# A change to a kernel

A Trainium2 kernel in raw Bass. Each change is traced through the code before it is run; then its result is given, and at the end why.

## The inputs

From the reference program:

~~~python
D_MODEL = 1024
BATCH = 1
SEQ = 256
DEPTH = 1
GRID_W = 64
CTX_LEN = 256
D_MIX = D_MODEL
RET_DIM = 64
RET_WIDTH = D_MIX // 2
RET_HEADS = RET_WIDTH // RET_DIM
RWKV_DIM = 64
RWKV_WIDTH = D_MIX - RET_WIDTH
RWKV_HEADS = RWKV_WIDTH // RWKV_DIM
DECAY_LORA = 64
ICLR_LORA = 64
GATE_LORA = 128
CHUNK = 128
CONV_W = 3
N_EXPERTS = 16
EC_CAPACITY = 2
D_EXPERT = D_MODEL
ROPE_BASE = 10000.0
NORM_EPS = 1e-6
RWKV_GN_EPS = 64e-5
RET_COLS = 5 * RET_WIDTH
RWKV_SPLITS = (RWKV_WIDTH, RWKV_WIDTH, RWKV_WIDTH, DECAY_LORA, DECAY_LORA, ICLR_LORA, GATE_LORA, GATE_LORA)
RWKV_COLS = sum(RWKV_SPLITS)
D_IN = RET_COLS + RWKV_COLS
DEPTH_2 = 2
HEAD_DIM = 64
N_MIXERS = 4
GROUP_WIDTH = D_MODEL // N_MIXERS
N_HEADS = GROUP_WIDTH // HEAD_DIM
ROPE_THETA = 10000.0
EPS = 1e-6
Q_BLOCK = 128
NEG_INF = -1e30
NSA_CMP_LEN = 32
NSA_CMP_STRIDE = 16
NSA_SLC_LEN = 64
NSA_TOP_N = 16
NSA_WINDOW = 512
NSA_FORCED_LOCAL = 2
DIFF_HALF = HEAD_DIM // 2
MLSTM_CHUNK = 64
MLSTM_CONV = 4
def setup_inputs(seed=0):
    out = dict(first_inputs(seed))
    for name, value in second_inputs(seed + 1).items():
        if name != "x":
            out[name + "_2"] = value
    return out
def setup_inputs(seed=0):
    import zlib
    import numpy as np
    out = dict(_drawn_inputs(seed))
    spreads = {}
    factors = {'rwkv_lnx_b': 5.495,
     'diff_norm_2': 5.199,
     'mlstm_conv_b_2': 4.265,
     'mlstm_norm_2': 7.881,
     'norm_ffn_2': 3.16,
     'nsa_cmp_pos_2': 3.262}
    for name, (base, spread) in spreads.items():
        noise = np.random.default_rng([zlib.crc32(name.encode()), seed]).standard_normal(out[name].shape)
        drawn = base * np.exp(spread * noise) if base else spread * noise
        out[name] = jnp.asarray(drawn.astype(out[name].dtype))
    for name, factor in factors.items():
        out[name] = (out[name] * factor).astype(out[name].dtype)
    return out
~~~

## The kernel

This version passes the check below. Parts that the changes do not touch are left out, as marked.

~~~python
from contextlib import ExitStack
import numpy as np
import concourse.bass as bass
from concourse import mybir
ALU = mybir.AluOpType
ACT = mybir.ActivationFunctionType
AX = mybir.AxisListType.X
F32 = mybir.dt.float32
P = 128
D = 1024
T = 256
# ... lines 12 to 18 stand in the diff
HD = 64
C = 64
EPS = 1e-6
GN_EPS = 64e-5
NEG = -1e30
NE = 16
CAP = 2 * T // NE
STREAM = (
# ... lines 27 to 30 left out
    + [("w_moe", i) for i in range(6 * NE)]
)
FF = 2816
NFT = FF // P
# ... lines 35 to 40 left out
class Arena:
    def __init__(self, nc, words):
        self.t = nc.alloc_sbuf_tensor("arena", [P, words], F32)
        self.low, self.high = 0, words
    def view(self, at, shape):
        n = int(np.prod(shape))
        v = self.t[:, at:at + n]
        names = "abcd"[:len(shape)]
        if len(shape) > 1:
            v = v.rearrange(f"p ({' '.join(names)}) -> p {' '.join(names)}",
                            **{names[i]: shape[i] for i in range(len(shape))})
        return v
    def keep(self, *shape):
        at = self.low
        self.low += int(np.prod(shape))
        assert self.low <= self.high, (self.low, self.high)
        return self.view(at, shape)
    def temp(self, *shape):
        self.high -= int(np.prod(shape))
        assert self.low <= self.high, (self.low, self.high)
        return self.view(self.high, shape)
class WeightStream:
    def __init__(self, nc, arrays):
        self.arrays = arrays
        self.ring = nc.alloc_sbuf_tensor("weight_ring", [P, NB, SLOT], F32)
        self.landed = [nc.alloc_semaphore(f"weights_landed_{i}") for i in range(NB + NX)]
        self.used = nc.alloc_semaphore("weight_slot_used")
        self.loaded = 0
# ... lines 69 to 74 stand in the diff
        turns = NB + NX
        place = []
        for n in range(len(STREAM)):
            if n < first:
                place.append(n % NB)
            elif n < end:
                at = (n - first) % turns
                place.append((first + at) % NB if at < NB else at)
            else:
                place.append((first + n - end) % NB)
        self.place = place
        self.before = [max((m for m in range(n) if place[m] == place[n]), default=-1) for n in range(len(STREAM))]
# ... lines 87 to 92 stand in the diff
            self.loaded = n + 1
            if n in self.early:
                continue
            if self.before[n] >= 0:
                sp.wait_ge(self.used, self.before[n] + 1)
            name, i = STREAM[n]
            sp.dma_start(self.slot(n), self.arrays[name][i]).then_inc(self.landed[self.place[n]], 16)
    def load_early(self, sp, n):
        assert self.before[n] < 0 and self.place[n] >= NB
        name, i = STREAM[n]
        sp.dma_start(self.slot(n), self.arrays[name][i]).then_inc(self.landed[self.place[n]], 16)
        self.early.add(n)
    def load_ahead(self, sp, n):
        self.reads_to += n
        self.load_to(sp, self.reads_to + NB)
    def await_landed(self, engine, n):
        engine.wait_ge(self.landed[self.place[n]], 16 * self.count[n])
    def take(self, pe):
        n = self.read
        pe.wait_ge(self.landed[self.place[n]], 16 * self.count[n])
# ... lines 113 to 125 left out
def partial_modulation(nc, K, bank, cond, w, used):
    for k in range(KT):
        j = k % 4
        last = nc.tensor.matmul(bank[32 * j:32 * j + 32], cond[:, k, :], w[:, k, :], start=(k < 4), stop=(k >= 4),
                                tile_position=(0, 32 * j), skip_group_check=True)
        if k == 4 and used is not None:
            last.then_inc(used, 1)
    return last
def partial_columns(nc, K, bank, w, used):
    for k in range(KT):
        s = k % 4
        last = nc.tensor.matmul(bank[32 * s:32 * s + 32], K.silu[:, k:k + 1].broadcast_to([P, 32]), w[:, k, :],
                                start=(k < 4), stop=(k >= 4), tile_position=(0, 32 * s), skip_group_check=True)
        if k == 4 and used is not None:
            last.then_inc(used, 1)
    return last
def modulate_and_norm(nc, K):
    A, W = K.A, K.W
    top = A.high
    x_ctx, x_lat = A.temp(TT, D), A.temp(TT, D)
    h = A.temp(2 * TT, D)
    cT = A.temp(KT * 2)
    cond = A.temp(KT, 32)
    part = A.temp(2, 512)
# ... lines 150 to 158 left out
    with nc.cleanup_on_exit():
# ... lines 160 to 168 left out
        with nc.Block() as block:
            @block.sync
            def _(sp):
# ... lines 172 to 175 left out
                sp.dma_start(brow[0:1, :], K.dram["b_mod"][:, 0:2 * D]).then_inc(in_rows, 16)
# ... lines 177 to 188 left out
            def _(pe):
# ... lines 190 to 193 left out
                def partial(c, w, used):
                    if c >= 2:
                        pe.wait_ge(part_kept, c - 1)
                    partial_modulation(nc, K, K.ps[:, c % 2, :], cond, w, used).then_inc(part_made, 1)
# ... lines 198 to 210 left out
                def half_projection(b):
                    for k in range(4):
                        last = nc.tensor.matmul(K.ps[:, 4 + b, 0:T], K.first_projection[:, k, P * b:P * b + P], K.hT[:, k, T:2 * T],
                                                start=(k == 0), stop=False, skip_group_check=True)
                        if b == 0 and k == 0:
                            last.then_inc(W.used, 1)
# ... lines 217 to 255 left out
            def _(act):
                def keep_part(c):
# ... lines 258 to 260 left out
                    nc.scalar.activation(part[:, c % 2, :], K.ps[:, c % 2, :], ACT.Copy).then_inc(part_kept, 1)
# ... lines 262 to 287 left out
            def _(dve):
# ... lines 289 to 312 left out
                nc.vector.tensor_scalar(ms, sumsq, 1.0 / D, EPS, ALU.mult, ALU.add).then_inc(ms_ready, 1)
# ... lines 314 to 334 left out
    A.high = top
def project_and_retain(nc, K):
    A, W = K.A, K.W
    low, high = A.low, A.high
# ... lines 339 to 362 left out
    with nc.cleanup_on_exit():
# ... lines 364 to 372 left out
        with nc.Block() as block:
# ... lines 374 to 386 left out
            def _(pe):
                slot = [0, K.first_projection]
                def product(job, bank, ks=range(KT)):
# ... lines 390 to 394 left out
                    for k in ks:
# ... lines 396 to 404 left out
                        if k == 0 and fresh:
                            last.then_inc(W.used, 3 if s == 1 else 1)
# ... lines 407 to 427 left out
                def scores(b):
# ... lines 429 to 431 left out
                    for i in range(2):
                        rows = slice(HD * i, HD * i + HD)
# ... lines 434 to 508 left out
                nc.tensor.nop().then_inc(W.used, 1)
# ... lines 510 to 630 left out
    A.low, A.high = low, high
def project_and_prepare(nc, K):
    A, W = K.A, K.W
    NS = T // C
    K.rwkv_low = A.low
    K.w0, K.w2, K.a2 = A.keep(H), A.keep(512), A.keep(512)
    K.g2 = A.keep(2, 512)
    K.vecs = A.keep(4, 4)
    K.dup_vecs = A.keep(2, H)
    K.masks = A.keep(6, C)
    K.pair_masks = A.keep(2, 2 * C)
    K.reset = A.keep(2, T)
    K.stateT = A.keep(H, HD)
    K.twice = A.keep(P)
    K.fold = K.twice[:, 0:HD]
    K.gn_eps = A.keep(1)
    K.dup_low = A.low
    da, dbk, tot = K.da, K.dbk, K.tot = A.keep(H, T), A.keep(H, NS, 2 * C), A.keep(4, H)
    K.dr = K.prod = None
# ... lines 650 to 662 left out
    with nc.cleanup_on_exit():
# ... lines 664 to 672 left out
        with nc.Block() as block:
# ... lines 674 to 691 left out
            def _(pe):
                slot = [None]
                def job(n):
# ... lines 695 to 700 left out
                    for k in range(KT):
# ... lines 702 to 706 left out
                        if k == 0 and n == 4:
                            last.then_inc(W.used, 1)
                    last.then_inc(projected, 1)
                def gate(p):
# ... lines 711 to 720 left out
                def double(p):
# ... lines 722 to 727 left out
                    place = lambda i, q, rows: K.ps[rows, 2 + 2 * i + q // 2, T * (q % 2):T * (q % 2) + T]
# ... lines 729 to 777 left out
                nc.tensor.nop().then_inc(W.used, 1)
# ... lines 779 to 891 left out
    A.high = top
    A.high += KT * 2 * T
def rwkv_prepare_stage(nc, K, s):
    A = K.A
    lat = s == LAT
    NS = T // C
    K.dup_low = A.low
    K.dar = A.keep(2, H, T)
    K.da, K.dr = K.dar[:, 0], K.dar[:, 1]
    K.dbk = A.keep(H, NS, 2 * C)
    K.prod_low = A.low
    K.prod = A.keep(4, T) if lat else None
    K.tot = A.keep(4, H)
    top = A.high
    if lat:
        sig, biases, gain = A.temp(KT), A.temp(2 * KT), A.temp(KT)
        part = [K.dr[:, 4 + 2 * c:6 + 2 * c, :].rearrange("p a t -> p (a t)") for c in range(2)]
# ... lines 909 to 921 left out
    with nc.cleanup_on_exit():
# ... lines 923 to 936 left out
        with nc.Block() as block:
# ... lines 938 to 955 left out
            def _(pe):
                def partial(c):
                    partial_columns(nc, K, K.ps[:, 4 + c, :], K.W.take(pe), K.W.used if c else None).then_inc(part_made, 1)
# ... lines 959 to 994 left out
                def double(p):
# ... lines 996 to 1004 left out
                    place = lambda i, q, rows: K.ps[rows, bank + 2 * i + q // 2, T * (q % 2):T * (q % 2) + T]
# ... lines 1006 to 1025 left out
                if lat:
                    pe.wait_ge(part_kept, 4)
                    for c in range(4):
                        for b in range(4):
                            last = nc.tensor.matmul(K.ps[:, 4, 4 * c + b:4 * c + b + 1], part[c][:, P * b:P * b + P], K.sel[:, 1:2],
                                                    start=True, stop=True, skip_group_check=True)
                            if c == 0 and b == 0:
                                last.then_inc(K.W.used, 1)
# ... lines 1034 to 1039 left out
            def _(act):
                nc.scalar.activation(K.glT, K.glT, ACT.Sigmoid).then_inc(gl_ready, 1)
# ... lines 1042 to 1059 left out
                def keep_part(c):
                    act.wait_ge(part_made, c + 1)
                    nc.scalar.activation(part[c], K.ps[:, 4 + c, :], ACT.Copy).then_inc(part_kept, 1)
# ... lines 1063 to 1153 left out
    A.high = top
# ... lines 1155 to 1160 left out
def rwkv_chunks_stage(nc, K, s):
    A = K.A
    lat = s == LAT
    if lat:
        K.y = A.temp(H, T)
        K.part = A.temp(4, 512)
# ... lines 1167 to 1172 left out
    low, lm = A.temp(2, 512), A.temp(3, 512)
# ... lines 1174 to 1203 left out
    with nc.cleanup_on_exit():
# ... lines 1205 to 1216 left out
        with nc.Block() as block:
# ... lines 1218 to 1222 left out
            def _(pe):
                after = waiter(pe)
                def partial(m):
                    partial_columns(nc, K, K.ps[:, (2, 3, 1)[m], :], K.W.take(pe), K.W.used if m else None).then_inc(part_made, 1)
# ... lines 1227 to 1332 left out
                                last = nc.tensor.matmul(K.ps[half[d], bank_of["S"][0], HD * h:HD * h + HD], pairs[:, third, d, h, 0:HD], sav[:, par, d, h, :],
                                                        start=True, stop=True, skip_group_check=True)
# ... lines 1335 to 1344 left out
            def _(act):
                after = waiter(act)
                for name, i in steps["act"]:
                    par, third = i % 2, i % 3
                    if name[0] == "e":
# ... lines 1350 to 1352 left out
                        if lat and (name, i) in (("e00", 0), ("e01", 0)):
                            last.then_inc(done["act"], 1)
                            act.wait_ge(part_made, g + 1)
                            nc.scalar.activation(K.part[:, g, :], K.ps[:, 2 + g, :], ACT.Copy).then_inc(part_kept, 1)
# ... lines 1357 to 1363 left out
                    elif name == "Etv":
# ... lines 1365 to 1367 left out
                        for d in range(2):
                            rows = half[1 - d]
# ... lines 1370 to 1391 left out
            def _(pool):
                after = waiter(pool)
                link = chain(pool, pool_step)
                for name, i in steps["pool"]:
# ... lines 1396 to 1403 left out
                    else:
# ... lines 1405 to 1410 left out
                        last = nc.gpsimd.tensor_tensor(heads(lm[:, lm_slot[name, i]]), heads(low[:, par]), mask(int(name[2]), H), ALU.mult)
# ... lines 1412 to 1451 left out
                        link(nc.vector.tensor_tensor(st, st, heads(K.ps[:, bank_of["S"][0], :]), ALU.add))
                        last = nc.vector.tensor_tensor(st, st, K.tot[:, i, :].unsqueeze(2).broadcast_to([P, H, HD]), ALU.mult)
                    last.then_inc(done["dve"], 1)
    A.high = top
    if not lat:
        A.low = K.dup_low
def rwkv_context(nc, K):
    rwkv_chunks_stage(nc, K, CTX)
def rwkv_latent(nc, K):
    rwkv_prepare_stage(nc, K, LAT)
    K.A.high = K.below_latent_v
    rwkv_chunks_stage(nc, K, LAT)
def outputs(nc, K):
    A, W = K.A, K.W
    y, prod, v = K.y, K.prod, K.rvT[:, LAT]
    end = A.t.shape[1]
    A.low = K.rwkv_low
# ... lines 1469 to 1487 stand in the diff
    pair = lambda ap, n: ap[:, 2 * n:2 * n + 2]
    wide = lambda n: K.ps[:, n, :].rearrange("p (h t) -> p h t", t=T)
    half = (slice(0, HD), slice(HD, P))
    part_bank = (0, 2, 1, 3)
    half_of = lambda ap, n: ap[:, 512 * n:512 * n + 512]
    var_bank, gate_bank, fold_bank = (4, 6, 4, 6), (5, 7, 5, 7), (4, 6)
    with nc.cleanup_on_exit():
# ... lines 1495 to 1501 left out
        fold_kept, mix_made, mix_squared, mean_ready, root_ready = (K.sem("o_" + n) for n in (
            "fold_kept", "mix_made", "mix_squared", "mean_ready", "root_ready"))
        mix_taken = K.sem("o_mix_taken")
        x_ready, normed, turned, h2T_kept, h2T_copied, logits = (K.sem("o_" + n) for n in (
            "x_ready", "normed", "turned", "h2T_kept", "h2T_copied", "logits"))
# ... lines 1507 to 1512 stand in the diff
                for n, at in enumerate((2, 5)):
                    sp.dma_start(rows[:, n, :], K.dram["b_mod"][0, D * at:D * at + D].partition_broadcast(P)).then_inc(rows_in, 16)
                    sp.dma_start(gains[:, n, :], K.dram["norm_gains"][2 * n + 1, :].partition_broadcast(P)).then_inc(rows_in, 16)
                sp.dma_start(K.wr, K.dram["w_router"]).then_inc(router_in, 16)
# ... lines 1517 to 1532 stand in the diff
                    partial_columns(nc, K, K.ps[:, part_bank[m], :], W.take(pe), W.used if m else None).then_inc(part_made, 1)
                def combine(m):
                    if m >= 2:
                        pe.wait_ge(part_kept, m - 1)
                    nc.tensor.matmul(K.ps[:, part_bank[m], :], K.sel[:, 1:2].broadcast_to([P, P]), part[:, m, :],
                                     start=True, stop=True).then_inc(gate_made, 1)
                def gates(n):
                    for j in range(2):
                        for d in range(2):
                            h = 2 * n + j
                            last = nc.tensor.matmul(K.ps[half[d], gate_bank[n], T * j:T * j + T], K.g2[:, d, HD * h:HD * h + HD],
                                                    K.glT[:, d, :], start=True, stop=True)
# ... lines 1545 to 1563 left out
                def turn(t):
                    pe.wait_ge(normed, t + 1)
# ... lines 1566 to 1570 left out
                def route(t):
                    pe.wait_ge(h2T_kept, t + 1)
                    pe.wait_ge(h2T_copied, t + 1)
                    for k in range(KT):
                        last = nc.tensor.matmul(K.ps[:, 0, NE * t:NE * t + NE], h2T[:, k, P * t:P * t + P], wr_scaled[:, k, :],
# ... lines 1576 to 1584 left out
                for b in range(4):
                    for d in range(2):
                        last = nc.tensor.matmul(K.ps[:, 6 + b // 2, T * (b % 2):T * (b % 2) + T], K.g2[:, d, P * b:P * b + P],
                                                K.glT[:, d, :], start=(d == 0), stop=(d == 1), skip_group_check=True)
# ... lines 1589 to 1601 left out
                product(w0, 0, 0, first).then_inc(W.used, 1)
# ... lines 1603 to 1623 left out
                product(w0, 0, 1, second).then_inc(W.used, 1)
                product(w1, 1, 1, second).then_inc(mix_made, 1)
                pe.wait_ge(mix_made, 2)
                nc.tensor.nop().then_inc(W.used, 1)
# ... lines 1628 to 1630 left out
                for k in range(KT):
                    nc.tensor.matmul(K.ps[:, 0, 0:TT * NE], K.shift2[:, k:k + 1].broadcast_to([P, P]),
                                     K.wr[:, k, :].unsqueeze(1).broadcast_to([P, TT, NE]),
# ... lines 1634 to 1639 left out
            def _(pool):
                pool.wait_ge(router_in, 32)
                nc.gpsimd.tensor_tensor(wr_scaled, K.wr, K.scale2.unsqueeze(2).broadcast_to([P, KT, NE]),
                                        ALU.mult).then_inc(wr_ready, 1)
                pool.wait_ge(rows_in, 64)
                for n in range(2):
                    pool.wait_ge(gate_read, 2 * n + 2)
                    both = part[:, 2 * n:2 * n + 2, :].rearrange("p a b -> p (a b)")
                    nc.gpsimd.tensor_tensor(rows[:, n, :], rows[:, n, :], both, ALU.add).then_inc(biased, 1)
                    pool.wait_ge(biased, n + 1)
# ... lines 1650 to 1656 stand in the diff
                    act.wait_ge(centred, n + 1)
                    nc.scalar.activation(pair(sq, n), pair(y, n), ACT.Square).then_inc(squared, 1)
                def keep_part(m):
                    if m == 3:
                        act.wait_ge(part_made, 1)
                    nc.scalar.activation(part[:, m, :], K.ps[:, part_bank[m], :], ACT.Copy).then_inc(part_kept, 1)
# ... lines 1663 to 1674 left out
                for m in range(4):
                    act.wait_ge(gate_made, m + 1)
                    nc.scalar.activation(part[:, m, :], K.ps[:, part_bank[m], :], ACT.Copy).then_inc(gate_read, 1)
                take_root(2)
                take_root(3)
                def square_mix(t):
                    act.wait_ge(mix_made, t + 1)
                    for n in range(2):
                        if n == 1:
                            act.wait_ge(mix_taken, 2 * t + 1)
                        nc.scalar.activation(half_of(junk[:, t, :], n), K.ps[:, 2 * t + n, :], ACT.Square,
                                             accum_out=sums[:, 2 * t + n:2 * t + n + 1]).then_inc(mix_squared, 1)
                square_mix(0)
                for t in range(TT):
                    act.wait_ge(mean_ready, 2 * t + 1)
                    nc.scalar.activation(scales[:, t:t + 1], ms[:, t:t + 1], ACT.Sqrt).then_inc(root_ready, 1)
                    act.wait_ge(x_ready, t + 1)
                    nc.scalar.activation(junk[:, t, :], K.x[:, t, :], ACT.Square, accum_out=sums[:, 4 + t:5 + t]).then_inc(mix_squared, 1)
# ... lines 1693 to 1696 left out
                    else:
                        nc.scalar.activation(part[:, 0, 0:1], K.ones[:, 0:1], ACT.Exp)
# ... lines 1699 to 1702 left out
            def _(dve):
# ... lines 1704 to 1740 left out
                def take_mix(t):
                    dve.wait_ge(mix_made, t + 1)
                    for n in (1, 0):
                        if n == 0:
                            dve.wait_ge(mix_squared, 3 * t + 1)
                        nc.vector.tensor_tensor(half_of(mix[:, t, :], n), K.ps[:, 2 * t + n, :], half_of(gt1, n),
                                                ALU.mult).then_inc(mix_taken, 1)
                    dve.wait_ge(mix_squared, 3 * t + 2)
                    link(nc.vector.tensor_tensor(ms[:, t:t + 1], sums[:, 2 * t:2 * t + 1], sums[:, 2 * t + 1:2 * t + 2], ALU.add))
                    nc.vector.tensor_scalar(ms[:, t:t + 1], ms[:, t:t + 1], 1.0 / D, EPS, ALU.mult, ALU.add).then_inc(mean_ready, 1)
# ... lines 1751 to 1753 left out
                for t in range(TT):
                    inverse_root(2 * t, t)
                    dve.wait_ge(mix_taken, 2 * t + 2)
                    nc.vector.scalar_tensor_tensor(K.x[:, t, :], mix[:, t, :], scales[:, t:t + 1], x_in[:, t, :],
                                                   ALU.mult, ALU.add).then_inc(x_ready, 1)
                    dve.wait_ge(mix_squared, 3 * t + 3)
                    nc.vector.tensor_scalar(ms[:, 2 + t:3 + t], sums[:, 4 + t:5 + t], 1.0 / D, EPS, ALU.mult, ALU.add).then_inc(mean_ready, 1)
                    inverse_root(2 * t + 1, 2 + t)
                    dve.wait_ge(x_ready, t + 1)
                    nc.vector.tensor_scalar(K.h2[:, t, :], K.x[:, t, :], scales[:, 2 + t:3 + t], None, ALU.mult).then_inc(normed, 1)
# ... lines 1764 to 1768 left out
    A.low = after_h2
    A.high = end
def route_and_experts(nc, K):
    A, W = K.A, K.W
    top = A.high
# ... lines 1774 to 1780 stand in the diff
    sel, weighted = (K.mixT[:, 4 * i:4 * i + 4, :].rearrange("p (t a) d -> p t (a d)", t=TT) for i in range(2))
    spread = A.temp(2, 4, P)
    top8, total = A.temp(TT), A.temp(TT)
# ... lines 1784 to 1790 stand in the diff
    affT_made, affT_kept, slot_ready, slot_made = (K.sem(n) for n in ("affT_made", "affT_kept", "slot_ready", "slot_made"))
    sel_ready, gathered, gather_kept, gather_taken = (K.sem(n) for n in ("sel_ready", "gathered", "gather_kept", "gather_taken"))
    wide_ready, wide_made, wide_kept, dve_step = (K.sem(n) for n in ("wide_ready", "wide_made", "wide_kept", "dve_step"))
    gu_made, gu_kept, gu_turned, gated, hid_ready = (K.sem(n) for n in (
        "gu_made", "gu_kept", "gu_turned", "gated", "hid_ready"))
    down_made, parts_kept, y_made, y_squared = K.sem("down_made"), K.sem("parts_kept"), K.sem("y_made"), K.sem("y_squared")
    ones_sqrt, half_kept = K.sem("ones_sqrt"), K.sem("half_kept")
    ms_ready, rooted, x_ready = K.sem("ms_ready"), K.sem("rooted"), K.sem("x_ready")
    K.x_ready, K.place_free = (x_ready, {1: 1, 0: 2}), (y_made, NE + 1)
    strip = lambda j: slice(CAP * j, CAP * j + CAP)
    GROUPS = NE // 4
    spot = lambda q, d: K.ps[:, d % 4, 0:P] if q == 0 else K.ps[:, 6 + d // 4, P * (d % 4):P * (d % 4) + P]
# ... lines 1803 to 1809 stand in the diff
            pe.wait_ge(sel_ready, 4 if q else 2)
            for d in range(KT):
                if q == 0 and d >= 4:
                    pe.wait_ge((gather_kept, gather_taken)[d % 2], (d - 4) // 2 + 1)
                for t in range(TT):
# ... lines 1815 to 1824 left out
        def scatter(e):
            pe.wait_ge(parts_kept, e + 1)
            if e == NE - 1:
# ... lines 1828 to 1830 left out
            for t in (1, 0):
                for n in range(2):
                    last = nc.tensor.matmul(K.ps[:, 2 * t + n, :], scatter_to[:, e // 4 % 2, e % 4, P * t:P * t + P],
                                            parts[:, n, :], start=(e == 0), stop=(e == NE - 1))
                if e == NE - 1 and t == 1:
# ... lines 1836 to 1843 left out
        for t in range(TT):
            last = nc.tensor.transpose(K.ps[:, 6, NE * t:NE * t + NE], nth[experts_row, P * t:P * t + P],
# ... lines 1846 to 1848 left out
        for e in range(NE):
# ... lines 1850 to 1856 left out
            for s in range(4):
# ... lines 1858 to 1864 left out
                if s < 3:
                    last.then_inc(W.used, 1)
# ... lines 1867 to 1872 left out
            for c in range(4):
                last = nc.tensor.transpose(K.ps[:, 5, P * c:P * c + P], gu[:, P * c:P * c + P], K.ident)
                if c == 0:
                    last.then_inc(W.used, 1)
# ... lines 1877 to 1889 left out
            for i in range(2):
# ... lines 1891 to 1896 left out
                if i == 0:
                    last.then_inc(W.used, 1)
            last.then_inc(down_made, 1)
            pe.wait_ge(down_made, e + 1)
            nc.tensor.nop().then_inc(W.used, 1)
# ... lines 1902 to 1905 left out
    def scalar(act):
# ... lines 1907 to 1924 left out
        for e in range(NE):
            act.wait_ge(gu_turned, e + 1)
            turned = K.ps[:, 5, :].rearrange("p (c j t) -> p j c t", j=4, t=CAP)
            nc.scalar.activation(gate, turned[:, 0:2], ACT.Silu).then_inc(gated, 1)
# ... lines 1929 to 1944 left out
        for n, t in enumerate((1, 0)):
            act.wait_ge(y_made, NE + n)
# ... lines 1947 to 1950 left out
    def vector(dve, norm_next):
        link = chain(dve, dve_step)
        rows = experts_row
        nc.vector.tensor_reduce(top8, K.ps[:, 0, 0:TT * NE].rearrange("p (t e) -> p t e", e=NE), AX, ALU.max,
# ... lines 1955 to 1957 left out
        nc.vector.tensor_tensor(aff, aff, total.unsqueeze(2).broadcast_to([P, TT, NE]),
# ... lines 1959 to 1962 left out
        for n in range(4):
            link(nc.vector.max(best[rows, 8 * n:8 * n + 8], among[rows]))
            link(nc.vector.match_replace(left[rows, n % 2, :], best[rows, 8 * n:8 * n + 8], among[rows], -1.0))
            among = left[:, n % 2, :]
        link(nc.vector.tensor_scalar(above[rows], among[rows], 0.0, None, ALU.is_lt))
        ones = K.ones[rows, 0:1].broadcast_to([NE, T])
        link(nc.vector.tensor_tensor_scan(nth[rows], ones, above[rows], 0.0, ALU.mult, ALU.add))
        nc.vector.tensor_tensor(nth[rows], nth[rows], above[rows], ALU.mult).then_inc(slot_ready, 1)
        dve.wait_ge(slot_made, 1)
        for these in (slice(0, 4), slice(4, NE)):
            count = these.stop - these.start
            for t in range(TT):
                nc.vector.tensor_tensor(sel[:, t, :].rearrange("p (e c) -> p e c", c=CAP)[:, these],
                                        K.ps[:, 6, NE * t:NE * t + NE][:, these].unsqueeze(2).broadcast_to([P, count, CAP]),
                                        places.unsqueeze(1).broadcast_to([P, count, CAP]),
# ... lines 1978 to 1984 left out
        for t in range(TT):
            link(nc.vector.tensor_tensor(weighted[:, t, :].rearrange("p (e c) -> p e c", c=CAP),
                                         sel[:, t, :].rearrange("p (e c) -> p e c", c=CAP),
                                         aff[:, t, :].unsqueeze(2).broadcast_to([P, NE, CAP]), ALU.mult))
        def widen(q):
            for t in range(TT):
                if q:
                    dve.wait_ge(wide_made, 2 * (q - 1) + t + 1)
                w = weighted[:, t, P * q:P * q + P].rearrange("p (e c) -> p e c", c=CAP)
                nc.vector.tensor_copy(spread[:, t].rearrange("p e (r c) -> p e r c", c=CAP),
                                      w.unsqueeze(2).broadcast_to([P, 4, 4, CAP])).then_inc(wide_ready, 1)
        widen(0)
        for e in range(NE):
# ... lines 1998 to 2003 left out
                dve.wait_ge(down_made, e)
            turned = K.ps[:, 5, :].rearrange("p (c j t) -> p j c t", j=4, t=CAP)
            nc.vector.tensor_tensor(hidT, gate, turned[:, 2:4], ALU.mult).then_inc(hid_ready, 1)
            if e % 4 == 0 and e // 4 + 1 < GROUPS:
                widen(e // 4 + 1)
# ... lines 2009 to 2014 stand in the diff
            dve.wait_ge(rooted, n + 1)
            link(nc.vector.reciprocal(root[:, t:t + 1], root[:, t:t + 1]))
            link(nc.vector.scalar_tensor_tensor(y[:, t, :], K.ps[:, 2 * t:2 * t + 2, :].rearrange("p a b -> p (a b)"),
                                                root[:, t:t + 1], K.gt2, ALU.mult, ALU.mult))
            if t == 0:
                norm_next(dve)
            nc.vector.tensor_tensor(K.x[:, t, :], K.x[:, t, :], y[:, t, :], ALU.add).then_inc(x_ready, 1)
    A.high = top
    A.low = K.base
    return sync, tensor, scalar, vector
def mixing(nc, K, layer):
    A, W = K.A, K.W
    A.low = K.base
    top = A.high
# ... lines 2029 to 2031 left out
    o = A.temp(TT, D)
    h = K.mixT.rearrange("p k t -> p (k t)").rearrange("p (t d) -> p t d", d=D)
    hT = A.temp(KT, T)
    gain = K.gains[:, 2 * layer, :]
# ... lines 2036 to 2048 left out
    part, negm = A.temp(256), A.temp(2, 4)
# ... lines 2050 to 2076 left out
    (x_in, x_at), place_free = K.x_ready, K.place_free
    items = before_units + [first_fill] + [name for u, fill in enumerate(fills) for name in around(u) + fill] + after_units
    at = {name: n for n, name in enumerate(items)}
# ... lines 2080 to 2110 left out
    rope_landed, rest_landed, x_ready = K.sem("rope_landed"), K.sem("rest_landed"), K.sem("x_ready")
    K.x_ready = (x_ready, {0: 1, 1: 2})
# ... lines 2113 to 2133 left out
    def turn_input(pe, place, t):
        pe.wait_ge(h_ready, place + 1)
# ... lines 2136 to 2142 left out
    def norm_to_h(dve, link, place, t):
        dve.wait_ge(squared, place + 1)
        nc.vector.tensor_scalar(ms[:, t:t + 1], sums[:, t:t + 1], 1.0 / D, EPS, ALU.mult, ALU.add).then_inc(ms_ready, 1)
        dve.wait_ge(xrooted, place + 1)
# ... lines 2147 to 2150 left out
    def tensor(pe, turn_next):
# ... lines 2152 to 2154 left out
        def job(n, bank, ks):
# ... lines 2156 to 2160 left out
            for k in ks:
# ... lines 2162 to 2172 left out
                if k == 0 and first and s:
                    last.then_inc(W.used, 1)
# ... lines 2175 to 2184 left out
        def item(name):
# ... lines 2186 to 2203 left out
            elif name in ("mq0", "mq1"):
                i = int(name[2])
                pe.wait_ge(uc_ready, once)
                for b in range(2):
                    for j in range(2):
                        rows = slice(HD * j, HD * j + HD)
# ... lines 2210 to 2216 left out
            elif name[:2] == "qk":
# ... lines 2218 to 2220 left out
                for head in range(4):
                    rows = slice(HD * (head % 2), HD * (head % 2) + HD)
# ... lines 2223 to 2235 left out
        def score(u):
# ... lines 2237 to 2241 left out
            if kind == "diff":
                pe.wait_ge(rotated, rot_count["bk"])
                for b in range(2):
                    for s in range(2):
                        rows = slice(32 * (2 * i + s), 32 * (2 * i + s) + 32)
                        last = nc.tensor.matmul(K.ps[:, s, T * b:T * b + n], zT[rows, 6 + b, q], zT[rows, 8 + b, 0:n],
                                                start=True, stop=True, tile_position=(32 * (2 * i + s), 0))
            elif kind == "mlstm":
                pe.wait_ge(d_ready, once)
                for head in range(4):
                    for k in range(t + 1):
                        place = T * (head // 2) + P * k
# ... lines 2254 to 2256 left out
            else:
# ... lines 2258 to 2261 left out
                for head in range(4):
                    rows = slice(HD * (head % 2), HD * (head % 2) + HD)
# ... lines 2264 to 2306 left out
        def out_product(g, t, parts=range(4)):
            kept(f"o{g}")
            for part in parts:
# ... lines 2310 to 2314 left out
                if g == 0 and t == 0 and part == 0:
                    last.then_inc(W.used, 1)
# ... lines 2317 to 2362 left out
        nc.tensor.nop().then_inc(W.used, 2)
    def scalar(act):
# ... lines 2365 to 2399 left out
        def keep(u):
            kind, t, i = units[u]
            act.wait_ge(turned, u + 1)
            if u >= 2:
                act.wait_ge(pv_made, u - 1)
            if kind == "cmp":
                last = nc.scalar.activation(probsT[0:16, u % 2, 0:4, :], K.ps[0:16, 2, :]
                                            .rearrange("p (n q) -> p n q", q=P), ACT.Copy)
            else:
                count = maps(u) * (t + 1)
                for first in range(0, count, 4):
                    some = min(4, count - first)
                    last = nc.scalar.activation(probsT[:, u % 2, first:first + some, :],
                                                K.ps[:, 2 + first // 4, 0:P * some].rearrange("p (n q) -> p n q", q=P), ACT.Copy)
            last.then_inc(pt_kept, 1)
        def norm(place, t):
            act.wait_ge(x_in, x_at[t])
            nc.scalar.activation(h[:, t, :], K.x[:, t, :], ACT.Square, accum_out=sums[:, t:t + 1]).then_inc(squared, 1)
            act.wait_ge(ms_ready, place + 1)
            nc.scalar.activation(xroot[:, t:t + 1], ms[:, t:t + 1], ACT.Sqrt).then_inc(xrooted, 1)
        def keep_turned(place, t):
            act.wait_ge(t_made, 2 * place + 2)
# ... lines 2422 to 2462 left out
    def vector(dve, meanwhile, norm_next):
# ... lines 2464 to 2538 left out
        def output(u):
# ... lines 2540 to 2553 left out
            elif kind in ("slc", "win"):
                link(nc.vector.tensor_tensor(by_head(part), src, by_coef, ALU.mult))
                nc.vector.tensor_tensor(dst, dst, by_head(part), ALU.add).then_inc(o_taken, 1)
# ... lines 2557 to 2585 left out
        def cut_blocks():
            dve.wait_ge(took["act"], ordinal[at["j11"]])
            for i in range(2):
                for a in range(2):
                    rows = slice(HD * a, HD * a + HD)
                    view = zT[rows, 2 + i, 16 * a:16 * a + 240].rearrange("p (n l) -> p l n", l=16)
# ... lines 2592 to 2594 left out
        def scale_turned(place, t):
            dve.wait_ge(t_made, 2 * place + 1)
# ... lines 2597 to 2659 left out
        for t in range(TT):
            dve.wait_ge(out_made, t + 1)
            nc.vector.tensor_tensor(K.x[:, t, :], K.x[:, t, :], K.ps[:, 6 - 6 * t:8 - 6 * t, :].rearrange("p a b -> p (a b)"),
                                    ALU.add).then_inc(x_ready, 1)
            if t == 0:
                norm_next(dve)
    A.high = top
    return sync, tensor, scalar, vector, turn_first, norm_first
def feed_forward(nc, K, layer):
    A, W = K.A, K.W
    A.low = K.base
# ... lines 2671 to 2673 left out
    gate, up = A.temp(2, 4, 256), A.temp(3, 256)
    first, u2, u3 = A.temp(2, 256), A.temp(2, 256), A.temp(2, 256)
    sums, ms, root = A.temp(4), A.temp(4), A.temp(4)
    hidT, block_sums, hid_sums = A.temp(4, NFT // 2, P), A.temp(2, 4, 1024), A.temp(4, NFT // 2, P)
# ... lines 2678 to 2694 left out
    x_in, x_at = K.x_ready
# ... lines 2696 to 2701 left out
    y_made, x_ready, dve_step = (K.sem(n) for n in ("y_made", "x_ready", "dve_step"))
# ... lines 2703 to 2705 left out
    K.x_ready, K.place_free = (x_ready, {1: 1, 0: 2}), (y_made, 7)
    def sync(sp):
        W.load_ahead(sp, 3 * FCH)
        if last_layer:
            sp.dma_start(final_gain, K.dram["norm_final_2"].partition_broadcast(P)).then_inc(final_in, 16)
# ... lines 2711 to 2725 left out
    def norm_to_h(dve, link, t):
        dve.wait_ge(squared, t + 1)
        nc.vector.tensor_scalar(ms[:, t:t + 1], sums[:, t:t + 1], 1.0 / D, EPS, ALU.mult, ALU.add).then_inc(ms_ready, 1)
# ... lines 2729 to 2733 left out
    def tensor(pe, turn_next=None):
        def product(u, name, w, bank):
# ... lines 2736 to 2738 left out
            for n in range(pairs(u)):
                for k in range(4):
# ... lines 2741 to 2751 left out
                    if name == "m1" and u >= 2 and n == 0 and k == 0:
                        last.then_inc(W.used, 2 if u == 2 else 1)
            last.then_inc(made, 1)
        def first_units():
# ... lines 2756 to 2759 left out
            pe.wait_ge(x_in, x_at[1])
# ... lines 2761 to 2795 left out
        def down(j, name, w):
            s = j // 2
            side = lambda n: block_sums[:, s % 2, n, :].rearrange("p (n d) -> p n d", d=512)[:, j % 2, :]
            part = lambda i, n: w.rearrange("p k n -> p (k n)").rearrange("p (j i n d) -> p j i n d", i=2, n=2, d=512)[:, j % 2, i, n, :]
# ... lines 2800 to 2812 left out
        for j in range(TAIL):
# ... lines 2814 to 2818 left out
            for n in range(1, 8):
# ... lines 2820 to 2827 left out
                if j % 2 == 0 and n == 1:
                    last.then_inc(W.used, 1)
# ... lines 2830 to 2832 left out
        for name in TAIL_ORDER:
# ... lines 2834 to 2836 left out
            for j in range(TAIL, NFT // 2):
# ... lines 2838 to 2840 left out
                if name == "m1" and j == TAIL:
                    last.then_inc(W.used, 1)
            last.then_inc(y_made, 1)
        pe.wait_ge(y_made, 7)
        nc.tensor.nop().then_inc(W.used, 2)
    def scalar(act):
        def norm(t):
            act.wait_ge(x_in, x_at[t])
# ... lines 2849 to 2869 left out
        for u in range(UNITS):
# ... lines 2871 to 2873 left out
            if u % 2 == 0:
# ... lines 2875 to 2877 left out
                nc.scalar.activation(gate[:, c % 2, 0, 0:n], K.ps[:, a, 0:n], ACT.Silu).then_inc(gate_opened, 1)
# ... lines 2879 to 2886 left out
        if last_layer:
            act.wait_ge(ones_sqrt, once)
            for n, t in enumerate((1, 0)):
                act.wait_ge(x_ready, n + 1)
# ... lines 2891 to 2893 left out
    def block_sum(dve, v, n):
# ... lines 2895 to 2902 left out
        if v < UNITS:
            view = lambda ap: ap.rearrange("p (k n f) -> p k n f", n=2, f=P)[:, :, 0:pairs(v), :]
# ... lines 2905 to 2910 left out
        else:
            view = lambda ap: ap.rearrange("p (n d) -> p n d", d=512)[:, 0:pairs(v), :]
# ... lines 2913 to 2925 left out
    def vector(dve, norm_next=None):
        link = chain(dve, dve_step)
        def unit(u):
# ... lines 2929 to 2943 left out
            if par:
# ... lines 2945 to 2947 left out
                nc.vector.tensor_tensor(opened, bank(0), gate[:, c % 2, 0, 0:n], ALU.mult).then_inc(hid_opened, 1)
# ... lines 2949 to 3006 left out
        def finish(n, t):
            dve.wait_ge(squared, 3 + n)
            nc.vector.tensor_scalar(ms[:, 2 + t:3 + t], sums[:, 2 + t:3 + t], 1.0 / D, EPS, ALU.mult, ALU.add).then_inc(ms_ready, 1)
# ... lines 3010 to 3015 left out
        nc.vector.tensor_tensor(x[1][0], x[1][0], bank("m4"), ALU.subtract).then_inc(x_ready, 1)
# ... lines 3017 to 3023 left out
        nc.vector.tensor_tensor(x[0][1], x[0][1], bank("m3"), ALU.add).then_inc(x_ready, 1)
        if last_layer:
            finish(1, 0)
    A.high = top
    return sync, tensor, scalar, vector, early_sums, turn_first, norm_first
def experts_and_layers(nc, K):
    with nc.cleanup_on_exit():
        parts, K.both = [], {}
        for part in ((route_and_experts,), (mixing, 0), (feed_forward, 0), (mixing, 1), (feed_forward, 1)):
            K.stage += 1
            parts.append(part[0](nc, K, *part[1:]))
        experts, mixing_0, feed_0, mixing_1, feed_1 = parts
        with nc.Block() as block:
            @block.sync
            def _(sp):
                for part in parts:
                    part[0](sp)
# ... lines 3041 to 3052 left out
            def _(act):
                for part in parts:
                    part[2](act)
# ... lines 3056 to 3062 left out
def first_and_second_block(nc, dram, out):
    K = Kept()
    K.nc, K.dram, K.out = nc, dram, out
    K.A = Arena(nc, 127 * 256 + 4 * KT + SLOT)
    K.W = WeightStream(nc, dram)
    K.out_stored = nc.alloc_semaphore("out_stored")
    K.parked = nc.dram_tensor("parked", (T + 1, D), F32).ap()
    K.ps = nc.alloc_psum_tensor("psum", [P, 8, 512], F32)
    A = K.A
    K.ident = A.keep(P)
# ... lines 3073 to 3083 stand in the diff
    K.rvT = A.temp(2, 4, T)
    K.below_latent_v = A.high + 4 * T
    K.rT = A.temp(4, T)
    K.rkT = A.temp(4, 2 * T)
    K.wlT = A.temp(2 * T)
    K.alT = A.temp(2 * T)
    K.hT = A.temp(KT, 2 * T)
    for n, stage in enumerate(STAGES):
        K.stage = n + 1
        stage(nc, K)
class Kept:
    stage = 0
    both = {}
    def sem(self, name):
        return self.nc.alloc_semaphore(f"stage{self.stage}_{name}")
# ... lines 3099 to 3110 left out
def layout(i):
# ... lines 3112 to 3119 left out
    a["second_bias_columns"] = f["b_mod"][0, 3 * D:5 * D].reshape(2 * KT, P).T
# ... lines 3121 to 3123 left out
    at = np.cumsum([0, 512, 512, 512, 64, 64, 64, 128, 128])
# ... lines 3125 to 3149 left out
    gains = np.stack([f["norm_mix_2"], f["norm_ffn_2"]], 1)
# ... lines 3151 to 3158 left out
    at = np.cumsum([0] + sizes)
# ... lines 3160 to 3186 left out
def tables():
# ... lines 3188 to 3222 left out
    back = (np.arange(TT)[None, :, None] * P + lane[:, None, None]) - np.arange(T)[None, None, :]
# ... lines 3224 to 3244 left out
~~~

## The check

Each version is built for the chip and then run in the instruction-level simulator with its race detector on. The run must end, and the outputs must be finite and agree with the reference within bounds. A version can fail by a data race, a semaphore race, a deadlock, NaN or inf, wrong values, a read of memory that it has not written, or a refusal by the build. The simulator fills memory that was never written with NaN and refuses most reads of bytes that still belong to an earlier tile.

## Change 1, to the kernel above

~~~diff
--- before.py
+++ after.py
@@ -12,7 +12,7 @@
 KT = D // P
 TT = T // P
 NB = 5
-NX = 5
+NX = 6
 SLOT = 4096
 CTX, LAT = 0, 1
 H = 8
@@ -69,6 +69,7 @@
         self.read = 0
         self.reads_to = 0
         self.extra = None
+        self.parking = None
         self.early = set()
         first = self.first_expert = STREAM.index(("w_moe", 0))
         end = first + 6 * NE
@@ -87,6 +88,8 @@
         self.count = [place[:n + 1].count(place[n]) for n in range(len(STREAM))]
     def slot(self, n):
         at = self.place[n]
+        if at == NB + NX - 1:
+            return self.parking
         return self.ring[:, at, :] if at < NB else self.extra[:, at - NB, :]
     def load_to(self, sp, end):
         for n in range(self.loaded, min(end, len(STREAM))):
@@ -1469,19 +1472,22 @@
     K.x = A.keep(TT, D)
     K.gt2 = A.keep(D)
     K.base = A.low
+    W.parking = A.view(K.rwkv_low, (SLOT,))
+    gt1 = A.keep(D)
+    assert A.low == K.rwkv_low + SLOT
     K.h2 = A.keep(TT, D)
     after_h2 = A.low
     sq, bonus = A.keep(H, T), A.keep(4, T)
-    x_in, gt1 = A.keep(TT, D), A.keep(D)
+    x_in = A.keep(TT, D)
     K.wr, wr_scaled = A.keep(KT, NE), A.keep(KT, NE)
     assert A.low <= K.prod_low
     junk = sq.rearrange("p h t -> p (h t)").rearrange("p (t d) -> p t d", d=D)
     assert A.high >= end - SLOT - D
     A.high = end - SLOT - D
     part, rows, gains, mix = K.part, A.temp(2, D), A.temp(2, D), A.temp(TT, D)
-    assert A.high >= end - NX * SLOT + SLOT
-    A.high = end - NX * SLOT
-    W.extra = A.view(A.high, (NX, SLOT))
+    assert A.high >= end - (NX - 1) * SLOT + SLOT
+    A.high = end - (NX - 1) * SLOT
+    W.extra = A.view(A.high, (NX - 1, SLOT))
     places = A.temp(CAP)
     sums, ms, scales = A.temp(6), A.temp(4), A.temp(4)
     h2T = K.mixT
@@ -1507,6 +1513,7 @@
         rows_in, x_in_landed, router_in, gains_in = (K.sem("o_" + n) for n in (
             "rows_landed", "x_landed", "router_landed", "gains_landed"))
         wr_ready, dve_step, biased = K.sem("o_wr_ready"), K.sem("o_dve_step"), K.sem("o_biased")
+        gt2_ready, parked = K.sem("o_gt2_ready"), K.sem("o_parked")
         with nc.Block() as block:
             @block.sync
             def _(sp):
@@ -1517,16 +1524,25 @@
                 sp.dma_start(places, K.dram["places"]).then_inc(router_in, 16)
                 sp.dma_start(x_in, K.dram["x"].rearrange("(t p) d -> p t d", p=P)).then_inc(x_in_landed, 16)
                 W.load_ahead(sp, 2)
-                for n in range(NX - 3):
+                for n in range(NX - 4):
                     W.load_early(sp, W.first_expert + NB + n)
                 sp.wait_ge(g_made, 4)
                 sp.dma_start(K.gains, K.dram["layer_gain_columns"]).then_inc(gains_in, 16)
                 sp.wait_ge(folded, 2)
                 sp.wait_ge(z_ready, 4)
                 sp.wait_ge(biased, 2)
-                W.load_early(sp, W.first_expert + NB + NX - 1)
+                W.load_early(sp, W.first_expert + NB + NX - 2)
                 W.load_ahead(sp, 2)
                 sp.wait_ge(gains_in, 16)
+                sp.wait_ge(gt2_ready, 1)
+                sp.wait_ge(mix_taken, 4)
+                sp.wait_ge(x_ready, 2)
+                sp.dma_start(K.parked[0:T].rearrange("(t p) d -> p t d", p=P), K.x).then_inc(parked, 16)
+                sp.dma_start(K.parked[T:T + 1], K.gt2[0:1, :]).then_inc(parked, 16)
+                sp.wait_ge(normed, 2)
+                sp.wait_ge(mix_squared, 6)
+                sp.wait_ge(parked, 32)
+                W.load_early(sp, W.first_expert + NB + NX - 1)
             @block.tensor
             def _(pe):
                 def partial(m):
@@ -1650,7 +1666,7 @@
                     if n == 0:
                         nc.gpsimd.tensor_tensor(gt1, rows[:, 0, :], gains[:, 0, :], ALU.mult).then_inc(gt1_ready, 1)
                 pool.wait_ge(z_ready, 4)
-                nc.gpsimd.tensor_tensor(K.gt2, rows[:, 1, :], gains[:, 1, :], ALU.mult)
+                nc.gpsimd.tensor_tensor(K.gt2, rows[:, 1, :], gains[:, 1, :], ALU.mult).then_inc(gt2_ready, 1)
             @block.scalar
             def _(act):
                 def square(n):
@@ -1774,7 +1790,7 @@
     sums, ms, root = A.keep(4), A.keep(2), A.keep(2)
     xsT = A.keep(2, KT, 4 * CAP)
     scatter_to = A.keep(2, 4, T)
-    W.extra = A.temp(NX, SLOT)
+    W.extra = A.temp(NX - 1, SLOT)
     places = A.temp(CAP)
     aff = A.temp(TT, NE)
     best = A.temp(CAP)
@@ -1784,7 +1800,8 @@
     affT, above, nth, _ = (A.temp(T) for _ in range(4))
     left = A.temp(2, T)
     gu, parts = A.view(A.high, (512,)), A.view(A.high + 512, (2, 512))
-    gate, hidT = A.temp(2, 4, CAP), A.temp(2, 4, CAP)
+    gate, hidT = (K.glT[:, i, :].rearrange("p (a b c) -> p a b c", a=2, b=4) for i in range(2))
+    back = K.sem("back")
     y, junk = K.h2, gu
     experts_row = slice(0, NE)
     maxed, expd, aff_ready = K.sem("maxed"), K.sem("expd"), K.sem("aff_ready")
@@ -1803,7 +1820,12 @@
     gathered_by = lambda q, d: d + 1 if q == 0 else KT + 2 * (q - 1) + d // 4 + 1
     wide_bank = lambda q, t: t if q == 0 else 6 + t
     def sync(sp):
-        W.load_ahead(sp, 6 * NE)
+        last = max(n for n in range(W.first_expert, W.first_expert + 6 * NE) if W.place[n] == NB + NX - 1)
+        W.load_ahead(sp, 6 * NE - NB)
+        sp.wait_ge(W.used, last + 1)
+        sp.dma_start(K.x, K.parked[0:T].rearrange("(t p) d -> p t d", p=P)).then_inc(back, 16)
+        sp.dma_start(K.gt2, K.parked[T, :].partition_broadcast(P)).then_inc(back, 16)
+        W.load_ahead(sp, NB)
     def tensor(pe):
         def gather(q):
             cols = slice(P * q, P * q + P)
@@ -2009,6 +2031,7 @@
         dve.wait_ge(down_made, NE)
         dve.wait_ge(y_made, NE - 1)
         nc.vector.tensor_copy(parts[:, 1, :], K.ps[:, 7, :]).then_inc(half_kept, 1)
+        dve.wait_ge(back, 32)
         for n, t in enumerate((1, 0)):
             dve.wait_ge(y_squared, n + 1)
             nc.vector.tensor_scalar(ms[:, t:t + 1], sums[:, t:t + 1], 1.0 / D, EPS, ALU.mult, ALU.add).then_inc(ms_ready, 1)
@@ -3073,11 +3096,11 @@
     K.ones = A.keep(P)
     K.head_ones = A.keep(P)
     K.sel = A.keep(2)
+    K.gains = A.view(A.low, (4, KT))
     K.first_scale, K.first_shift = A.keep(KT, 2), A.keep(KT, 2)
     K.mixT = A.keep(KT, T)
     K.glT = A.keep(2, T)
     K.conv = A.keep(16, 3)
-    K.gains = K.glT[:, 0, 0:4 * KT].rearrange("p (n k) -> p n k", k=KT)
     column = lambda n, count: K.conv.rearrange("p a b -> p (a b)")[:, KT * n:KT * (n + count)]
     K.silu, K.second, K.scale2 = column(0, 1), column(1, 2), column(3, 1)
     K.shift2 = K.second[:, 0:KT]
~~~

### Trace

1. The diff in order.
- `NX` 5→6: turns 10→11, one more `landed` semaphore.
- `self.parking`; `slot(n)` returns it for place 10.
- `outputs`: `parking` covers 4096 words from `K.rwkv_low`; `gt1` moves to right behind `K.gt2`; `h2`, `sq`, `bonus`, `x_in` shift; `W.extra` uses `NX - 1`.
- Semaphores `gt2_ready`, `parked`.
- SP: early loads renumbered, `K.x` and a row of `K.gt2` parked in DRAM, then an early load into parking.
- Pool: `gt2` increments `gt2_ready`.
- Experts: `extra` shape, `gate`/`hidT` on `K.glT`, semaphore `back`, split `load_ahead` with a restore, DVE wait.
- `K.gains` moves onto `first_scale`/`first_shift`.

2. Ring arithmetic. Write F for `first_expert`. Expert weight F+m goes to `at = m % 11`. m=0..4 use ring slots, 5..9 use extra[0..4], m=10 uses place 10, which is parking. Early loads: `range(NX - 4)` gives F+5 and F+6, as before. `NB + NX - 2` gives F+9, as before. The new one is F+10, place 10, `before` = -1, so the assert holds. Place 10 recurs at m=10, 21, ..., 54, ..., 87. This closes.

3. Restore in experts. `last` = F+87, so SP waits `used >= F+88`. `load_ahead(6 * NE - NB)` advances by 91 and loads 5 beyond that, 96 in all. m=95 has `before` m=84, so it waits for F+85. All 96 loads are therefore issued before the wait for F+88, and PE can reach that count without later loads. The following `load_ahead(sp, NB)` restores the total advance to 96. No cycle appears. `back` reaches 32 from two DMAs, and DVE waits for the full 32 before its final use of `K.gt2` and `K.x`.

4. Parking in outputs. SP waits `gt2_ready` 1, `mix_taken` 4 and `x_ready` 2 before reading `K.x` and `K.gt2`. `mix_squared` gains 2+1 per t, so 6 is reached at the end. `normed` 2 covers DVE's reads of `K.x`, `mix_squared` 6 covers ACT's, and `mix_taken` 4 covers reads of `gt1`. `parked` 32 means both copies landed: the Trainium skill's DMA page says only the full increment means all data landed. F+10's overwrite of x, gt2 and gt1 is ordered. DRAM rows 0..255 hold x and row 256 holds gt2, inside `T + 1` rows.

5. `K.gains` takes 4*8 = 32 words. `first_scale` and `first_shift` are 16 words each, 32 together, so the view fits exactly. Those belong to the first modulation, and the DMA comes after `g_made` 4. `gate` and `hidT` need 2*4*32 = 256 words each, the size of `K.glT[:, i, :]`. The last printed reads of `glT` are PE matmuls in `outputs`, before the experts block. No fault shows here.

6. New layout of `outputs`, in words from `K.rwkv_low`. `x` 0..2048, `gt2` 2048..3072, `gt1` 3072..4096, `h2` 4096..6144, `sq` 6144..8192, `bonus` 8192..9216, `x_in` 9216..11264, router arrays to 11520. The total is unchanged from before. Formerly `h2` was 3072..5120 and `gt1` 10240..11264.

7. What lives beneath, from `project_and_prepare`: `w0` 0..8, `w2` ..520, `a2` ..1032, `g2` ..2056, `vecs` ..2072, `dup_vecs` ..2088, `masks` ..2472, `pair_masks` ..2728, `reset` ..3240, `stateT` ..3752, `twice` 3752..3880 (its first 64 words are `K.fold`), `gn_eps` 3880..3881. `dup_low` is 3881. `dar` takes 4096 to 7977 and `dbk` 4096 to 12073 = `prod_low`. The assert 11520 <= 12073 passes. The new `gt1` lies over part of `reset`, all of `stateT`, `twice`/`fold` and `gn_eps`, and the first words of `dar`. Formerly the first write over these was `h2`, by DVE after x is ready, at the end of the stage.

8. Question: are those bytes dead when Pool writes `gt1`? Pool's sequence is `pool.wait_ge(rows_in, 64)`; for n=0, `pool.wait_ge(gate_read, 2)`, the add into rows, `pool.wait_ge(biased, 1)`, then `tensor_tensor(gt1, ...)`. `pool.wait_ge(z_ready, 4)` comes only after the loop and guards `gt2`, which lies over `vecs` and masks. So `gt1` is written as soon as two gate rows have been read by ACT.

9. ACT order: four copies, each after `gate_made` m+1 and incrementing `gate_read`, and only then `take_root(2)` and `take_root(3)`. Pool is released after the second copy. The two roots are therefore later on ACT and nothing makes Pool wait for them. The body of `take_root` is left out. The kept one-word `K.gn_eps` sits with the constants held for the later rwkv stages, and the group norm's roots are taken here, so it is the natural bias operand of that Sqrt. With it, ACT reads word 3880 while Pool may write words 3072..4096.

10. The same question for `K.fold`. `fold_bank` and `folded` show that folding happens in this stage, and SP's waits `folded` 2 and `z_ready` 4 stand together. The second fold covers heads whose z needs roots 2 and 3, both issued after all `gate_read` increments. A PE read of `K.fold` (3752..3816) for that pair is thus also later than the point where Pool is released. The fold lines are left out, but the order of roots against gate reads is printed. No printed semaphore joins `folded` work or roots 2 and 3 to Pool before `gt1`.

11. Could an indirect chain close it? `biased` is Pool's own increment and `router_in`/`rows_in` are loads. `gate_read` 2 carries only ACT's history before the third copy, which excludes roots 2 and 3. The old place of `gt1`, 10240..11264, lay over `dbk`, finished in the previous stage, so early writing was harmless there. The move removed that property and added no wait.

12. Forecast: the restore and the parking are well ordered. The exposed access is Pool's early write of `gt1` over `gn_eps` and `fold`, unordered with ACT's late roots and PE's second fold. A race detector should report it first. If it did not, wrong scales or folds would follow. The remaining doubt is the unseen operands of `take_root` and the fold matmuls.

Verdict before the run: it fails with a data race (chance of passing: 10 in 100).

### Result

The version failed with a data race.

~~~text
RaceCondition: Single-core race (core 0)
READ(arena) without proper synchronization with prior op WRITE(arena) which is Pool instruction #93, but this READ is only synchronized with Pool instructions through #90.
Prior Instruction I-5557 :  PL TensorTensor wait:S[stage6_o_biased]>=1 out=[dt.float32@arena_set+6098:[[36640, 128], [1, 1024]]] in=[dt.float32@arena_set+29472:[[36640, 128], [1, 1024]], dt.float32@arena_set+27424:[[36640, 128], [1, 1024]]] op=AluOpType.mult  update:S[stage6_o_gt1_ready]++1
Current Instruction I-5589 : ACT Activation wait:S[stage6_o_var_made]>=3 out=[dt.float32@arena_set+10194:[[36640, 128], [1, 512]]] in=[dt.float32@psum_set+2048:[[4096, 128], [1, 512]], dt.float32@arena_set+6906:[[36640, 128], [1, 1]], 0.015625, 0] func=ActivationFunctionType.Sqrt  update:S[stage6_o_rooted]++1
~~~

## Trying a fix

Step 9 found it: Pool #93 writes `gt1` at 6098..7122; ACT's Sqrt reads 6906, word 3880 from `K.rwkv_low` (3026), which is `gn_eps`. Moving `gt1` did it. Pool must first await `z_ready` 4 and, for step 10's likely late reads of `K.fold`, `folded` 2.

~~~diff
--- before.py
+++ after.py
@@ -1664,7 +1664,7 @@
                     nc.gpsimd.tensor_tensor(rows[:, n, :], rows[:, n, :], both, ALU.add).then_inc(biased, 1)
                     pool.wait_ge(biased, n + 1)
-                    if n == 0:
-                        nc.gpsimd.tensor_tensor(gt1, rows[:, 0, :], gains[:, 0, :], ALU.mult).then_inc(gt1_ready, 1)
                 pool.wait_ge(z_ready, 4)
+                pool.wait_ge(folded, 2)
+                nc.gpsimd.tensor_tensor(gt1, rows[:, 0, :], gains[:, 0, :], ALU.mult).then_inc(gt1_ready, 1)
                 nc.gpsimd.tensor_tensor(K.gt2, rows[:, 1, :], gains[:, 1, :], ALU.mult).then_inc(gt2_ready, 1)
             @block.scalar
~~~

Both products now follow all four z and both folds, so the roots' read of `gn_eps` and the fold matmuls' read of `K.fold` should be finished. `biased` still reaches 2 without the new waits, and no count changes. A deadlock would need a left-out wait on `gt1_ready` ahead of the folds; its use in `take_mix` comes after `mix_made`, so that is unlikely. A later fault in the parking or restore could still show. Chance of passing: 82 in 100.

The patched version passed the check.

With the two waits the check finds no race and no deadlock; the patched version was not run on a chip. The patch cures the fault and gives up Pool's early `gt1` product beside the later roots and folds. "Pool must first await" is too strong: a place for `gt1` off the kept words would also do. The `folded` wait rests on left-out fold lines and was not tested alone. The lines that increment `z_ready` are left out too, so that the two waits together follow the roots is borne out by the pass and not by printed code.

## Why change 1 failed

The rule comes from the message: ACT's read must be synchronized with Pool's write. In the original kernel `gt1` lay at words 10240 to 11264, over the finished `dbk`, so its early write hit nothing live. A chip is exposed too: the Trainium skill's architecture page says engines run in parallel and synchronize only through semaphores, so the bias could be a `gt1` value; not run.

The trace in hindsight. The trace's forecast was right. Steps 8 and 9 decided it, and both hold: Pool is released at `gate_read` 2, before roots 2 and 3. Step 9 inferred the bias operand of the left-out `take_root`, and the message settles it. The Sqrt's output at 10194 is `sq` at 3026 + 6144 plus 1024, which is pair 2. Step 10's second overlap, on `K.fold` at 3752 to 3816, rested on left-out fold lines and stays unconfirmed: the check stopped at its first race, and the patched version already waits for `folded` 2. Its pass also supports steps 2 to 5 on the ring, parking and restore, in the simulator only.

To carry over. When a buffer moves inside an arena that reuses kept words, list everything that lies under its new range and check that the buffer's first write there is ordered after the last access to each of them on every engine.
